# A change to a kernel

A Trainium2 kernel in raw Bass. Each change is traced through the code before it is run; then its result is given, and at the end why.

## The inputs

From the reference program:

~~~python
D_MODEL = 1024
BATCH = 1
SEQ = 512
DEPTH = 2
GRID_W = 64
CTX_LEN = 256
HEAD_DIM = 64
D_MIX = D_MODEL
A_HEADS = D_MIX // (2 * HEAD_DIM)
A_DIM = A_HEADS * HEAD_DIM
B_Q_HEADS = D_MIX // (2 * HEAD_DIM)
B_KV_HEADS = max(1, B_Q_HEADS // 4)
B_Q_DIM = B_Q_HEADS * HEAD_DIM
B_KV_DIM = B_KV_HEADS * HEAD_DIM
C_HEADS = D_MIX // HEAD_DIM
C_DIM = C_HEADS * HEAD_DIM
EVEN_SPLITS = (3 * A_DIM, A_DIM, A_HEADS, A_HEADS, A_HEADS, A_HEADS, B_Q_DIM, B_KV_DIM, B_KV_DIM)
IN_EVEN = sum(EVEN_SPLITS)
IN_ODD = 3 * C_DIM
SHORT_CONV = 3
DELTA_CHUNK = 64
Q_BLOCK = 128
NA_ROWS_MAX = 8
NA_COLS = 16
ROPE_THETA = 10000.0
N_EXPERTS = 16
EXPERT_FF = D_MODEL
EC_CAPACITY = 2
N_EVEN = (DEPTH + 1) // 2
N_ODD = DEPTH // 2
EPS = 1e-6
F32 = jnp.float32
kernel_name = 'hybrid_deltanet_gqa_natten_ecmoe_dit'
~~~

The reference program's inputs, by name, type and shape:

~~~text
x: float32 [1, 512, 1024]
c: float32 [1, 1024]
ctx: float32 [1, 256, 1024]
c_ctx: float32 [1024]
ada_w: float32 [2, 1024, 6144]
ada_b: float32 [2, 6144]
ln1_g: float32 [2, 1024]
ln2_g: float32 [2, 1024]
even_w_in: float32 [1, 1024, 2848]
even_conv_w: float32 [1, 3, 1536]
even_a_log: float32 [1, 2, 8]
even_dt_bias: float32 [1, 2, 8]
even_out_norm_g: float32 [1, 64]
even_q_norm_g: float32 [1, 64]
even_k_norm_g: float32 [1, 64]
even_w_out: float32 [1, 1024, 1024]
odd_w_in: float32 [1, 1024, 3072]
odd_rpb: float32 [1, 16, 15, 31]
odd_w_out: float32 [1, 1024, 1024]
router_w: float32 [2, 1024, 16]
expert_w_gate: float32 [2, 16, 1024, 1024]
expert_w_up: float32 [2, 16, 1024, 1024]
expert_w_down: float32 [2, 16, 1024, 1024]
final_norm_g: float32 [1024]
~~~

## The kernel

This version passes the check below. Parts that the changes do not touch are left out, as marked.

~~~python
from contextlib import ExitStack
import numpy as np
import concourse.bass as bass
from concourse import mybir
from concourse.alu_op_type import AluOpType as ALU
ACT = mybir.ActivationFunctionType
AX = mybir.AxisListType.X
F32 = mybir.dt.float32
P = 128
D = 1024
KT = D // P
CTX, LAT = 256, 512
TOK = CTX + LAT
CT, LT = CTX // P, LAT // P
NT = CT + LT
HD = 64
AH = 8
OH = 16
NE = 16
# ... lines 20 to 24 left out
LO = CTX + PADL
# ... lines 26 to 30 left out
def host_constants():
# ... lines 32 to 41 left out
    base = np.concatenate([np.eye(P, dtype=np.float32), np.ones((P, P), np.float32),
                           np.tile(np.arange(1, 65, dtype=np.float32), (P, 1)),
# ... lines 44 to 50 left out
def bias_windows(rpb):
    q, wi = np.meshgrid(np.arange(128), np.arange(256), indexing="ij")
    out = []
    for j in (0, 1, 3):
        qc, qr = 16 * j + q // 8, q % 8
        kc, kr = 16 * j - 8 + wi // 8, wi % 8
        first = np.clip(qc - 8, 0, 48)
# ... lines 58 to 60 left out
    return np.ascontiguousarray(np.stack(out), dtype=np.float32)
def paired(m):
    return m.reshape(KT // 2, P, 2, -1).transpose(0, 2, 1, 3).reshape(D, -1)
def lay_out(a):
# ... lines 65 to 68 left out
    perm = np.concatenate([np.arange(64) + 64 * h for h in (0, 4, 1, 5, 2, 6, 3, 7)])
# ... lines 70 to 77 left out
    d = dict(
# ... lines 79 to 82 left out
        wrest=tiles(c(np.concatenate([w[:, 2592:2848], w[:, 2048:2080]], 1)), 2),
        wq=tiles(c(w[:, 2080:2592][:, perm]), 2), wz=tiles(c(w[:, 1536:2048]), 2),
        wconv=c(w[:, :1536].reshape(KT, P, CONV_TILES, P).transpose(2, 1, 0, 3).reshape(CONV_TILES, P, KT * P)),
# ... lines 86 to 92 stand in the diff
        wout1=a["odd_w_out"][0], fin_g=a["final_norm_g"], bias=bias_windows(a["odd_rpb"][0]),
    )
# ... lines 95 to 98 left out
        self.eng, self.sem, self.count = eng, sem, 0
# ... lines 100 to 109 left out
def bc(ap, shape):
    return ap.broadcast_to(shape)
def build(nc, t, out):
    ctx = ExitStack()
    with ctx:
        def sb(name, words):
            return ctx.enter_context(nc.sbuf_tensor(name + "_sb", [P, words], F32))
        def sem(name):
            return ctx.enter_context(nc.semaphore(name))
        ps = ctx.enter_context(nc.psum_tensor("ps", [P, 8, 512], F32))
        hs = sb("h", NT * D)
        H = hs[:, :].rearrange("p (t d) -> p t d", t=NT)
# ... lines 122 to 124 left out
        IDENT, ONES, SLOT, PIDX = base_t[:, 0:P], base_t[:, P:2 * P], base_t[:, 256:320], base_t[:, 320:321]
# ... lines 126 to 137 left out
        EPSC, ONE = eps_t[:, 0:1], eps_t[:, 1:2]
# ... lines 139 to 141 left out
        def region(first, words, pattern=None, **kw):
            assert first + words <= WORK, (first, words, WORK)
            ap = work[:, first:first + words]
            return ap.rearrange(pattern, **kw) if pattern else ap
# ... lines 146 to 153 left out
        def add(kind, *args):
            stream.append((kind, args))
            return len(stream) - 1
        def landed(pe, u):
            pe.wait_ge(w_land[u % RING], 16 * (u // RING + 1 + (3 * NPAIR if u >= U_MOE[0] else 0)))
            return ring[:, u % RING, :]
# ... lines 160 to 166 left out
        rows_ok = sem("rows_ok")
# ... lines 168 to 173 left out
        ROWS = rows_t[:, :].rearrange("p (r n) -> p r n", r=3)
# ... lines 175 to 182 left out
        def ada_at(l, n):
            return U_GATE0 + n - 32 if l == 0 and n >= 32 else U_ADA[l] + n
        def ada_matmuls(pe, l, n, bank):
            _, r, k, i = ada_unit(l, n)
            w = landed(pe, ada_at(l, n))
            for a in range(2):
                q = 2 * (i // 3) + a
                mm = pe.matmul(ps[32 * q:32 * q + 32, bank, :], sT[:, k, :], w[:, a * 512:(a + 1) * 512],
                               start=(k == 0), stop=(k == KT - 1))
            mm.then_inc(w_free, 1)
# ... lines 193 to 214 left out
        def ada_rows_dve(dve, l, r, bank):
            if r == 0:
                dve.wait_ge(ada1_in if l else rows_in, 16)
            dve.wait_ge(w_free, ada_at(l, 16 * r + 15) + 1)
            nc.vector.tensor_tensor(ROWS[:, r, :], ps[:, bank, :], ROWS[:, r, :], ALU.add).then_inc(rows_ok, 1)
# ... lines 220 to 248 left out
        def norm_act(act, n, tiles, junk, ctx_too, w, A, ready):
# ... lines 250 to 258 left out
            nc.scalar.activation(stat_t[:, 8 + tiles[0]:8 + NT], stat_t[:, tiles[0]:NT], ACT.Sqrt,
                                 bias=EPSC, scale=1.0 / D).then_inc(rt_ok, 1)
# ... lines 261 to 269 left out
        def norm_dve(dve, n, tiles, xn, w, A, by_column=False):
# ... lines 271 to 281 left out
            for k in range(KT):
                dve.wait_ge(tr_ok, KT * runs + k + 1)
                dst, src = A[:, k, LO:LO + LAT], ps[:, 2 * (k % 2), :]
                if by_column:
                    dst = dst.rearrange("p (c r) -> p r c", r=8)
                    src = src.rearrange("p (r c) -> p r c", r=8)
                nc.vector.tensor_scalar(dst, src, AT[:, w, 0, k:k + 1], modT[:, 0, 3 * w, k:k + 1],
                                        ALU.mult, ALU.add).then_inc(am_ok, 1)
        def norm_pe(pe, n, tiles, xn, ctx_too):
            runs, tiles0, ctx0 = before(n)
            pe.wait_ge(xn_ok, tiles0 + len(tiles))
            for k in range(KT):
# ... lines 294 to 297 left out
                for tt in tiles:
                    bank, col = (2 * (k % 2) + 1, tt * P) if tt < CT else (2 * (k % 2), (tt - CT) * P)
                    tr = pe.transpose(ps[:, bank, col:col + P], xn[:, tt, cols(k)], IDENT)
                tr.then_inc(tr_ok, 1)
# ... lines 302 to 305 left out
        A = region(0, KT * AW, "p (k t) -> p k t", k=KT)
# ... lines 307 to 309 left out
        VB = region(11008, NT * P, "p (t n) -> p t n", t=NT)
# ... lines 311 to 314 left out
            return region(15232 + 96 * n, words)
        LA, TMPG, TMPE = small(0), small(1), small(2)
# ... lines 317 to 328 stand in the diff
        SQJ = region(28360, 1280, "p (b n) -> p b n", b=2)
        ROWT = region(29640, TOK)
        DTB, ALOG = region(30408, 16), region(30424, 16)
# ... lines 332 to 337 stand in the diff
        U_BLK = []
        for b in range(3):
            U_BLK.append(len(stream))
            for k2 in range(4):
                add("blk", b, k2)
# ... lines 343 to 351 left out
        U_OUT0 = len(stream)
# ... lines 353 to 357 left out
            "g_mm", "g_act", "g_diff", "g_ek", "g_tr", "g_rowT", "g_rows"))
        bsq_ok, bss_ok, brt_ok, bqk_ok, bqt_mm, bqt_dve, bqt_act = (sem(n) for n in (
# ... lines 360 to 366 stand in the diff
        def proj_pe(pe):
# ... lines 368 to 391 left out
        def proj_act(act):
            for j in range(NT, 3 * NT):
                tt = j % NT
                projected(act, j // NT, tt)
                if j < 2 * NT:
                    nc.scalar.copy(QKB[:, tt, 0:512], ps[:, j % 4, :]).then_inc(tp_act, 1)
# ... lines 398 to 442 left out
        def gates_pe(pe):
# ... lines 444 to 454 left out
            for tt in range(NT):
                tr = pe.transpose(ps[0:32, 5 + tt // 4, tt % 4 * P:(tt % 4 + 1) * P],
# ... lines 457 to 469 left out
        def bnorm_dve(dve, step):
            for tt in range(NT):
                dve.wait_ge(bsq_ok, tt + 1)
                nc.vector.tensor_reduce(SS[:, tt * 10:tt * 10 + 10], SQJ[:, tt % 2, :].rearrange(
                    "p (h d) -> p h d", d=HD), AX, ALU.add).then_inc(bss_ok, 1)
# ... lines 475 to 477 left out
            for tt in range(NT):
# ... lines 479 to 495 left out
                nc.vector.tensor_tensor(x2, T[2], T[3], ALU.add).then_inc(bqk_ok, 1)
        def btrans_pe(pe):
            for tt in range(NT):
# ... lines 499 to 502 left out
                if tt >= 2:
                    pe.wait_ge(bqt_dve, tt - 1)
                    pe.wait_ge(bqt_act, tt - 1)
                for c in range(5):
# ... lines 507 to 621 stand in the diff
        QKVT = region(20900, NT * 3 * 512, "p (t n) -> p t n", t=NT)
        cv_zero, cv_x, cv_c, cv_s, cv_tr, cv_outd, cv_outa, cv_xc = (sem(n) for n in (
            "cv_zero", "cv_x", "cv_c", "cv_s", "cv_tr", "cv_outd", "cv_outa", "cv_step"))
        def conv_pe(pe):
            def back(c):
# ... lines 627 to 631 left out
                for tt in range(NT):
                    bank, col = (b, (tt - CT) * P) if tt >= CT else (b + 1, tt * P)
                    tr = pe.transpose(ps[:, bank, col:col + P], CC[:, c % 3, tt * P:(tt + 1) * P], IDENT)
                tr.then_inc(cv_tr, 1)
            for c in range(CONV_TILES):
# ... lines 637 to 640 left out
                for k in range(KT):
                    pe.matmul(ps[:, b + 1, 0:CTX], w[:, k, :], A[:, k, 0:CTX], start=(k == 0), stop=(k == KT - 1))
# ... lines 643 to 645 left out
                    back(c - 2)
# ... lines 647 to 653 stand in the diff
            for c in range(CONV_TILES + 3):
                if c < CONV_TILES:
# ... lines 656 to 659 left out
                    nc.scalar.copy(XS[:, c % 2, 2 + CTX:2 + TOK], ps[:, 2 * (c % 2), :]).then_inc(cv_x, 1)
                if 1 <= c <= CONV_TILES:
# ... lines 662 to 666 left out
                    nc.scalar.activation(CC[:, m % 3, CTX:TOK], CV[:, m % 2, CTX + 1:TOK + 1], ACT.Silu).then_inc(cv_s, 1)
                    if c == CONV_TILES - 1:
                        dnorm_roots_act(act)
                if c >= 3:
                    m = c - 3
                    act.wait_ge(cv_tr, m + 1)
                    nc.scalar.copy(QKVT[:, 0:CT, m * P:(m + 1) * P],
                                   ps[:, 5 + 2 * (m % 2), 0:CTX].rearrange("p (t n) -> p t n", n=P)).then_inc(cv_outa, 1)
                if c == CONV_TILES - 2:
# ... lines 676 to 682 stand in the diff
            last.then_inc(cv_zero, 1)
            for c in range(CONV_TILES + 2):
                if c < CONV_TILES:
# ... lines 686 to 691 left out
                    nc.vector.scalar_tensor_tensor(y, x[:, 2:n + 2], CW[:, c, 2:3], y, ALU.mult, ALU.add).then_inc(cv_c, 1)
# ... lines 693 to 709 left out
        def heads(first, n=P):
# ... lines 711 to 724 left out
        S = region(30504, 1024, "p (d q n) -> p d q n", d=2, q=4)
# ... lines 726 to 745 left out
        (dn_e, dn_rb, dn_t, dn_kt, dn_qt, dn_rm, dn_eye, dn_v, dn_wd, dn_lp, dn_la, dn_ld, dn_cp, dn_cd, dn_ktl, dn_ok, dn_ra) = (
            sem("dn_" + n) for n in "e rb t kt qt rm eye v wd lp la ld cp cd ktl ok ra".split())
        GT_, V32_, G64_, VAB_ = range(4)
        def lp(stage, g, t_, d=1):
            return 12 * g + ((t_ + 1, 2 + t_ + 1)[stage] if stage < G64_ else 4 * (stage - 1) + 2 * t_ + d + 1)
# ... lines 751 to 758 left out
        def cp(what, i):
            first = 5 * i if first_of(i) else 5 * i - 2
# ... lines 761 to 1177 left out
        def dn_dve(dve, step):
            prep_dve(dve, 0, step)
            inverse = Inverse(dve, 0, step)
            inverse.end()
            for g in range(2):
                prep_dve(dve, g + 1, step)
                inverse = Inverse(dve, g + 1, step)
# ... lines 1185 to 1192 left out
        def eye_pool(pool, g):
# ... lines 1194 to 1198 left out
            first = flat[:, 0:32]
# ... lines 1200 to 1215 left out
        def keys_pool(pool, i):
            tt, d = ORDER[i]
            if first_of(i):
                g = [lo for lo, _ in RUNS].index(i)
                pool.wait_ge(dn_la, lv(VAB_, g, 1))
                if g == 2:
                    pool.wait_ge(dn_ld, lv2(VAB_, 1))
# ... lines 1223 to 1225 left out
            nc.gpsimd.tensor_tensor(KTL[:, i % 2], k, col(v4(EK)[:, tt, d, :]), ALU.mult).then_inc(dn_ktl, 1)
        def zero_pool(first):
            nc.gpsimd.memset(ring_t[:, first * 1024:(first + 4) * 1024], 0.0).then_inc(dn_zero, 1)
        def dn_pool(pool):
# ... lines 1230 to 1244 left out
            pool.wait_ge(dn_lp, lp(G64_, 1, 1, 1))
            zero_pool(4)
# ... lines 1247 to 1255 stand in the diff
                tt, d = PREP[n]
                if n == 11:
                    sp.wait_ge(dn_lp, lp(V32_, 0, 1))
# ... lines 1259 to 1284 left out
            sp.wait_ge(dn_la, lv(VAB_, 0, 1))
            for i in range(FIRST):
# ... lines 1287 to 1299 stand in the diff
                if tt == 0:
                    act.wait_ge(dn_ok, len(ORDER))
                if tt >= 2:
                    act.wait_ge(head_ss, NT + tt - 1)
                nc.scalar.activation(OJ[:, tt % 2, :], YC[:, tt, 0:512], ACT.Square).then_inc(head_sq, 1)
            act.wait_ge(head_ss, 2 * NT)
            nc.scalar.activation(OSS[:, 1, :], OSS[:, 0, :], ACT.Sqrt, bias=EPSC, scale=1.0 / HD).then_inc(head_rt, 1)
        def gated_dve(dve, step):
            for tt in range(NT):
                dve.wait_ge(head_sq, NT + tt + 1)
                nc.vector.tensor_reduce(OSS[:, 0, tt * 8:tt * 8 + 8], OJ[:, tt % 2, :].rearrange("p (h d) -> p h d", d=HD),
                                        AX, ALU.add).then_inc(head_ss, 1)
            dve.wait_ge(head_rt, 2)
            step(nc.vector.reciprocal(OSS[:, 2, :], OSS[:, 1, :]))
            zs = ZS.rearrange("p t (h d) -> p (t h) d", d=HD)
            step(nc.vector.tensor_tensor(zs, zs, bc(GO.unsqueeze(1), [P, NT * 8, HD]), ALU.mult))
            for tt in range(NT):
                o = YC[:, tt, 0:512].rearrange("p (h d) -> p h d", d=HD)
                step(nc.vector.tensor_tensor(o, o, bc(OSS[:, 2, tt * 8:tt * 8 + 8].unsqueeze(2), [P, 8, HD]), ALU.mult))
# ... lines 1319 to 1325 stand in the diff
                for tt in range(NT):
                    bank, col = (2 * (k % 2) + 1, tt * P) if tt < CT else (2 * (k % 2), (tt - CT) * P)
# ... lines 1328 to 1341 stand in the diff
                if j >= 4:
                    pe.wait_ge(ok_sem, base + j - 3)
                c = ycols(tt)
                for k in range(KT):
                    w = landed(pe, u0 + k)
                    mm = pe.matmul(ps[:, 4 + j % 4, :], c(k), w[:, half * 512:half * 512 + 512],
                                   start=(k == 0), stop=(k == KT - 1))
                    if j == 2 * len(tiles) - 1:
                        mm.then_inc(w_free, 1)
                if j < 2 * len(tiles) - 1:
                    mm.then_inc(mm_sem, 1)
        def outproj_dve(dve, u0, tiles, mm_sem, prod_sem, ok_sem, w, PROD, base=0):
            n = 2 * len(tiles)
            for j in range(n + 1):
                if j < n:
                    tt, half = tiles[j // 2], j % 2
# ... lines 1358 to 1364 left out
                if j >= 1:
                    tt, half = tiles[(j - 1) // 2], (j - 1) % 2
                    dve.wait_ge(ok_sem, base + j)
                    hh = H[:, tt, half * 512:half * 512 + 512]
                    nc.vector.tensor_tensor(hh, hh, PROD[:, (j - 1) % 4, :], ALU.add).then_inc(prod_sem, 1)
# ... lines 1370 to 1374 left out
        HID, HIDC = region(7680, D), region(8704, 512)
# ... lines 1376 to 1380 left out
        LG, AFF = (region(28800 + 96 * i, 96, "p (t e) -> p t e", t=NT) for i in range(2))
        MX = region(29088, 24, "p (w t) -> p w t", w=4)
        XG, XGC = region(13312, D), region(14336, D)
# ... lines 1384 to 1392 left out
        AFFC = region(30040, CT * 48, "p (t e) -> p t e", t=CT)
# ... lines 1394 to 1417 left out
        def pick_pe(pe, l):
# ... lines 1419 to 1423 left out
            for i, tt in enumerate(tiles_of(l)):
# ... lines 1425 to 1428 left out
                tr = pe.transpose(ps[:, 6 + tt // 4, tt % 4 * P:tt % 4 * P + P], LT4[:, tt, :], IDENT)
# ... lines 1430 to 1531 left out
        def turned(l, p):
            return 2 * p + 1 if l == 0 else 2 * NPAIR + p + 1
# ... lines 1534 to 1675 left out
        def moe_pool(pool, l):
            def at(picks):
# ... lines 1678 to 1709 left out
        def expert_rows(sp, l, p, i):
            name = ("expert_w_gate", "expert_w_up", "expert_w_down")[i // 8]
            src = t[name][l].rearrange("(q e) (k r j) n -> q e k r (j n)", e=2, r=P, j=2)
            to, land = place(i)
            src = src[p, i % 2, i // 2 % 4, :, :].rearrange("q r n -> (q r) n")
# ... lines 1715 to 1750 left out
        RB = region(29696, 2 * 512, "p (b n) -> p b n", b=2)
        YR = QO
# ... lines 1753 to 1762 stand in the diff
            return m * P if m < CT else CTX + (m - CT) * P
# ... lines 1764 to 1806 left out
        def oproj_act(act):
            for c in range(KT):
                act.wait_ge(w_free, U_OQ + c + 1)
                nc.scalar.activation(QO[:, c, :], ps[:, c % 4, :], ACT.Copy, scale=HD ** -0.5).then_inc(o_ac, 1)
            for i, m in enumerate(VTILES):
                if m != EDGE:
                    act.wait_ge(o_vmm, 2 * i + 2)
                    nc.scalar.copy(VO[:, m, 512:1024], ps[:, 2 * (i % 2) + 1, :]).then_inc(o_ac, 1)
                else:
                    act.wait_ge(w_free, U_OV + KT)
                    nc.scalar.copy(VO[0:64, EDGE, 512:1024], ps[0:64, 2 * (i % 2) + 1, :])
                    nc.scalar.copy(VO[64:128, CT, 512:1024], ps[64:128, 2 * (i % 2) + 1, :]).then_inc(o_ac, 1)
        def oproj_dve(dve):
# ... lines 1820 to 1828 left out
            for i, m in enumerate(VTILES):
                dve.wait_ge(o_vmm, 2 * i + 1)
                if m != EDGE:
                    nc.vector.tensor_copy(VO[:, m, 0:512], ps[:, 2 * (i % 2), :]).then_inc(o_da, 1)
# ... lines 1833 to 1846 stand in the diff
                    for e in range(2):
                        mm = pe.matmul(ps[:, b + e, col:col + 256], QO[half(e), c, j * P:(j + 1) * P],
# ... lines 1849 to 1864 stand in the diff
                    m = i if i < 2 else CT + j + i - 2
                    for e in range(2):
                        mm = pe.matmul(ps[half(e), 6 + c % 2, j * P:(j + 1) * P],
                                       VO[:, m, (2 * c + e) * HD:(2 * c + e + 1) * HD],
                                       OPT[:, n % 2, e, i * P:(i + 1) * P], start=(i == 0), stop=(i == 3))
# ... lines 1870 to 1882 stand in the diff
                c, j = n // LT, n % LT
                turn(n, 0)
                if j == 1 and c >= 1:
                    spread(c - 1, n)
                if n + 2 < UNITS:
                    scores(n + 2)
# ... lines 1889 to 1917 stand in the diff
                loc = ps[:, b:b + 2, CTX:512]
                nc.vector.tensor_tensor(loc, loc, BIAS[:, c % 2, kind, :].rearrange("p (e n) -> p e n", e=2), ALU.add) \
# ... lines 1920 to 1926 stand in the diff
                if j == 0 and c >= 1:
                    inverse(c - 1)
                if j == 3 and c >= 1:
                    heads_out(c - 1)
            turned(UNITS - 1)
            inverse(KT - 1)
# ... lines 1933 to 1953 stand in the diff
                                         accum_out=OSUM[:, 2 * n + e:2 * n + e + 1]).then_inc(gq_exp, 1)
                if n >= 1:
                    turned(n - 1)
                if j == 1 and c >= 1:
                    spread(c - 1)
            turned(UNITS - 1)
            spread(KT - 1)
        def odd_pe(pe):
# ... lines 1962 to 1967 left out
            def ycols(tt):
                pe.wait_ge(gq_o, R0 + KT)
                return lambda k: YR[:, k, (tt - CT) * P:(tt - CT + 1) * P]
            outproj_pe(pe, U_OUT1, list(range(CT, NT)), ycols, op_mm, op_ok, OP0)
        def odd_dve(dve, step):
# ... lines 1973 to 1980 left out
            dve.wait_ge(op_x, OP0 + 2 * LT)
# ... lines 1982 to 2048 left out
        def _(sp):
# ... lines 2050 to 2066 left out
            sp.wait_ge(all_out, 16 * LT)
        @block.tensor
        def _(pe):
# ... lines 2070 to 2079 left out
            for n in range(36, 48):
                ada_matmuls(pe, 0, n, 4)
            pe.wait_ge(g_act, 1)
            pe.wait_ge(g_rowT, 1)
# ... lines 2084 to 2098 stand in the diff
            odd_pe(pe)
            norm_pe(pe, "n2_1", range(CT, NT), XM, False)
# ... lines 2101 to 2161 left out
            final_act(act)
        @block.gpsimd
# ... lines 2164 to 2170 stand in the diff
            pool.dma_start(rows_t[:, :], t["adab"][1]).then_inc(ada1_in, 16)
# ... lines 2172 to 2178 stand in the diff
            pool.wait_ge(w_free, U_MOE[0])
            pool.dma_start(WR, t["router"][0].rearrange("p (k e) -> p k e", k=KT)).then_inc(mo["wr"], 16)
            moe_pool(pool, 0)
            odd_pool(pool)
            pool.wait_ge(op_mm, OP0)
# ... lines 2184 to 2196 left out
~~~

## The check

Each version is built for the chip and then run in the instruction-level simulator with its race detector on. The run must end, and the outputs must be finite and agree with the reference within bounds. A version can fail by a data race, a semaphore race, a deadlock, NaN or inf, wrong values, a read of memory that it has not written, or a refusal by the build. The simulator fills memory that was never written with NaN and refuses most reads of bytes that still belong to an earlier tile. The race detector takes semaphore waits and drains, with what follows from them, as order. Queue order serves between TensorE's matmuls and transposes, except in the row-tile case below; on another engine it does not order a compute instruction's write after an earlier compute instruction's read, whatever the distance. It also counts as data races, when nothing orders them, two engines on one PSUM bank and 32-partition quadrant, reads included; two matmuls from different row tiles of one tiling mode into one bank and quadrant; and two Pool instructions in which different Q7 cores both read or both write the same 16 partitions, the cores being counted from each operand's start partition. A wait on an engine's compute instruction covers its earlier compute instructions. Most reads of SBUF or PSUM bytes last written under another tensor's name are refused, padding included.

## Change 1, to the kernel above

~~~diff
--- before.py
+++ after.py
@@ -86,7 +86,7 @@
         cw=c(a["even_conv_w"][0].reshape(3, CONV_TILES, P).transpose(2, 1, 0).reshape(P, -1)),
         dt_bias=c(a["even_dt_bias"][0].reshape(16)), a_log=c(a["even_a_log"][0].reshape(16)),
         go=c(a["even_out_norm_g"][0]), gq=c(a["even_q_norm_g"][0]), gk=c(a["even_k_norm_g"][0]),
-        wout0=a["even_w_out"][0],
+        wout0=c(a["even_w_out"][0][np.concatenate([np.arange(512), 512 + perm])]),
         router=c(np.stack([paired(r) for r in a["router_w"]]).reshape(2, KT, P, 16).transpose(0, 2, 1, 3).reshape(2, P, -1)),
         expert_w_gate=a["expert_w_gate"], expert_w_up=a["expert_w_up"], expert_w_down=a["expert_w_down"],
         oq=chan(odd[:, 0:1024]), ok=chan(odd[:, 1024:2048]), wv=c(odd[:, 2048:]),
@@ -317,12 +317,13 @@
         EG, EK, EGL, GLAST = small(3), small(4), small(5), small(6)
         SS, RS = small(7, 192), region(16096, 104)
         RSUM = RS[:, 0:48]
-        NEGM = RS[:, 48:50]
+        NEGM = RS[:, 48:52]
         RINV = RS[:, 56:104]
-        QTP = region(16200, 8 * TOK, "p (s t) -> p s t", s=8)
+        QT = region(16200, 4 * TOK, "p (c t) -> p c t", c=4)
+        PB = region(19272, 4 * TOK, "p (b e n) -> p b e n", b=2, e=2)
         KTB = region(22344, TOK)
-        PB = region(23112, 2 * TOK, "p (b n) -> p b n", b=2)
-        PT = region(24648, 2 * TOK, "p (b n) -> p b n", b=2)
+        PT = region(23112, 4 * TOK, "p (b e n) -> p b e n", b=2, e=2)
+        RBG = region(26440, 2 * 512, "p (b n) -> p b n", b=2)
         ROPE = region(26184, 256, "p (t w c) -> p t w c", t=LT, w=2)
         RTMP = region(26440, 4 * 320, "p (w n) -> p w n", w=4)
         GAIN = region(27720, 640)
@@ -332,6 +333,7 @@
         GO = region(30440, 64)
         CW = region(30504, CONV_TILES * 3, "p (c w) -> p c w", w=3)
         YC = H
+        YT = region(0, KT * TOK, "p (k t) -> p k t", k=KT)
         U_ADA = [0, 0]
         for n in range(32):
             add("ada", 0, n)
@@ -360,7 +362,7 @@
             "bsq_ok", "bss_ok", "brt_ok", "bqk_ok", "bqt_mm", "bqt_dve", "bqt_act"))
         gq_s, gq_max, gq_exp, gq_tr, gq_pta, gq_ptd, gq_pv, gq_o, gq_rinv = (sem(n) for n in (
             "gq_s", "gq_max", "gq_exp", "gq_tr", "gq_pta", "gq_ptd", "gq_pv", "gq_o", "gq_rinv"))
-        qtp_zero, qtp_load = sem("qtp_zero"), sem("l0_rows_in")
+        qtp_load = sem("l0_rows_in")
         WIDTH = [REST, 512, 512]
         def tok_cols(tt):
             return tt * P if tt < CT else LO + (tt - CT) * P
@@ -507,115 +509,181 @@
                     tr = pe.transpose(ps[:, b + c // 4, c % 4 * P:(c % 4 + 1) * P], QKB[:, tt, c * P:(c + 1) * P], IDENT)
                 tr.then_inc(bqt_mm, 1)
         def btrans_dve(dve):
-            dve.wait_ge(qtp_zero, 1)
             for tt in range(NT):
                 dve.wait_ge(bqt_mm, tt + 1)
-                nc.vector.tensor_copy(QTP[0:64, 0::2, tt * P:(tt + 1) * P],
-                                      ps[0:64, 2 * (tt % 2), :].rearrange("p (s n) -> p s n", s=4)).then_inc(bqt_dve, 1)
+                nc.vector.tensor_copy(QT[:, :, tt * P:(tt + 1) * P],
+                                      ps[:, 2 * (tt % 2), :].rearrange("p (c n) -> p c n", c=4)).then_inc(bqt_dve, 1)
         def btrans_act(act):
-            act.wait_ge(qtp_zero, 1)
             for tt in range(NT):
                 act.wait_ge(bqt_mm, tt + 1)
-                nc.scalar.copy(QTP[64:128, 1::2, tt * P:(tt + 1) * P],
-                               ps[64:128, 2 * (tt % 2), :].rearrange("p (s n) -> p s n", s=4))
                 nc.scalar.copy(KTB[:, tt * P:(tt + 1) * P], ps[:, 2 * (tt % 2) + 1, 0:P]).then_inc(bqt_act, 1)
-        ITEMS = 8 * NT
-        def keys(n):
-            return CTX if n // 8 < CT else TOK
+        PAIRS = 4 * NT
+        hd_r, hd_rb, gq_half = sem("hd_r"), sem("hd_rb"), sem("gq_half")
+        def half(e):
+            return slice(64 * e, 64 * e + 64)
+        def short(n):
+            return n // 4 < CT
+        def exps(n, j=None):
+            return 2 * n + max(n - 4 * CT, 0) + (j or 0)
+        SCORES = ps[:, 0:3, :].rearrange("p b n -> p (b n)")
         def gqa_pe(pe):
             pe.wait_ge(bqt_dve, NT)
             pe.wait_ge(bqt_act, NT)
             def scores(n):
-                if n >= 2:
-                    pe.wait_ge(gq_exp, n - 1)
-                b, q = 2 * (n % 2), QTP[:, n % 8, n // 8 * P:(n // 8 + 1) * P]
-                mm = pe.matmul(ps[:, b, 0:min(512, keys(n))], q, KTB[:, 0:min(512, keys(n))], start=True, stop=True)
-                if keys(n) > 512:
-                    mm = pe.matmul(ps[:, b + 1, 0:keys(n) - 512], q, KTB[:, 512:keys(n)], start=True, stop=True)
+                if n >= 1:
+                    pe.wait_ge(gq_exp, exps(n))
+                tt, c = n // 4, n % 4
+                if short(n):
+                    parts = [(0, 0, 0, CTX), (1, 2, 0, CTX)]
+                else:
+                    parts = [(0, 0, 0, 512), (1, 1, 0, 256), (1, 2, 256, 512), (0, 1, 512, 256)]
+                for e, bank, first, width in parts:
+                    col = 256 if (e, bank) == (1, 1) else 0
+                    if (e, bank) == (0, 1):
+                        pe.wait_ge(gq_half, n - 4 * CT + 1)
+                    mm = pe.matmul(ps[:, bank, col:col + width], QT[half(e), c, tt * P:(tt + 1) * P],
+                                   KTB[half(e), first:first + width], start=True, stop=True)
+                    if (e, bank) == (1, 1):
+                        mm.then_inc(gq_half, 1)
                 mm.then_inc(gq_s, 1)
+            def turn(n):
+                for e in range(2):
+                    pe.wait_ge(gq_exp, exps(n, e + 1))
+                    if n >= 1:
+                        pe.wait_ge((gq_ptd, gq_pta)[e], n)
+                    for i in range(2 if short(n) else 4):
+                        tr = pe.transpose(ps[:, 3 + e, i * P:(i + 1) * P], PB[:, n % 2, e, i * P:(i + 1) * P], IDENT)
+                    tr.then_inc(gq_tr, 1)
+                if short(n):
+                    return
+                pe.wait_ge(gq_exp, exps(n, 3))
+                if n % 4 == 0:
+                    pe.wait_ge(hd_rb, n // 4)
+                for e in range(2):
+                    for i in range(2):
+                        tr = pe.transpose(ps[:, 5, (2 * e + i) * P:(2 * e + i + 1) * P],
+                                          PB[:, n % 2, e, (4 + i) * P:(5 + i) * P], IDENT)
+                tr.then_inc(gq_tr, 1)
             def values(n):
-                nk, kv = keys(n) // P, n % 2
+                tt, c, nk = n // 4, n % 4, CT if short(n) else NT
+                pe.wait_ge(gq_ptd, n + 1)
                 pe.wait_ge(gq_pta, n + 1)
-                pe.wait_ge(gq_ptd, n + 1)
+                if c == 0 and tt >= 1:
+                    pe.wait_ge(gq_o, tt)
+                for i in range(nk):
+                    for e in range(2):
+                        mm = pe.matmul(ps[half(e), 6, c * P:(c + 1) * P], VB[:, i, e * HD:(e + 1) * HD],
+                                       PT[:, n % 2, e, i * P:(i + 1) * P], start=(i == 0), stop=(i == nk - 1))
+                mm.then_inc(gq_pv, 1)
+            def spread(tt):
+                pe.wait_ge(gq_rinv, tt + 1)
+                pe.wait_ge(gq_ptd, 4 * tt + 4)
+                for c in range(4):
+                    for e in range(2):
+                        i = 8 * tt + 2 * c + e
+                        mm = pe.matmul(ps[half(e), 5, c * P:(c + 1) * P], bc(RINV[:, i:i + 1], [P, HD]), IDENT,
+                                       start=True, stop=True)
+                mm.then_inc(hd_r, 1)
+            scores(0)
+            for n in range(PAIRS):
+                if n + 1 < PAIRS:
+                    scores(n + 1)
+                turn(n)
+                if n >= 1:
+                    values(n - 1)
                 if n % 8 == 0 and n >= 8:
-                    pe.wait_ge(gq_o, n // 8)
-                for c in range(nk):
-                    mm = pe.matmul(ps[:, 6, n % 8 * HD:(n % 8 + 1) * HD], PT[:, n % 2, c * P:(c + 1) * P],
-                                   VB[:, c, kv * HD:(kv + 1) * HD], start=(c == 0), stop=(c == nk - 1))
-                mm.then_inc(gq_pv, 1)
-            scores(0)
-            for n in range(ITEMS):
-                if n + 1 < ITEMS:
-                    scores(n + 1)
-                pe.wait_ge(gq_exp, n + 1)
-                if n >= 1:
-                    pe.wait_ge(gq_pta, n)
-                    pe.wait_ge(gq_ptd, n)
-                nk = keys(n) // P
-                for c in range(nk):
-                    bank, col = (4 + c // 4, c % 4 * P) if nk > 2 else (4 + c, 0)
-                    tr = pe.transpose(ps[:, bank, col:col + P], PB[:, n % 2, c * P:(c + 1) * P], IDENT)
-                tr.then_inc(gq_tr, 1)
-                if n % 16 == 0 and n >= 16:
-                    pe.wait_ge(rows_ok, 3 + n // 16)
+                    pe.wait_ge(rows_ok, 3 + n // 8)
                 if n == 0:
                     pe.wait_ge(g_act, 1)
                     pe.wait_ge(g_rowT, 1)
-                ada_matmuls(pe, 1, n, 7)
-                if n >= 1:
-                    values(n - 1)
-            values(ITEMS - 1)
+                landed(pe, ada_at(1, 2 * n))
+                landed(pe, ada_at(1, 2 * n + 1))
+                ada_matmuls(pe, 1, 2 * n, 7)
+                ada_matmuls(pe, 1, 2 * n + 1, 7)
+                if n % 4 == 3:
+                    spread(n // 4)
+            values(PAIRS - 1)
         def gqa_dve(dve, step):
-            def copy_p(n):
-                dve.wait_ge(gq_tr, n + 1)
+            def maxima(n):
+                dve.wait_ge(gq_s, n + 1)
+                if n >= 2:
+                    dve.wait_ge(gq_exp, exps(n - 1))
+                for e in range(2):
+                    i = 2 * (n % 2) + e
+                    src = ps[:, 2 * e, 0:CTX] if short(n) else SCORES[:, TOK * e:TOK * e + TOK]
+                    nc.vector.tensor_reduce(NEGM[:, i:i + 1], src, AX, ALU.max, negate=True).then_inc(gq_max, 1)
+            def turned(n):
+                dve.wait_ge(gq_tr, exps(n, 1))
                 if n >= 2:
                     dve.wait_ge(gq_pv, n - 1)
-                m = 512 if keys(n) > CTX else P
-                nc.vector.tensor_copy(PT[:, n % 2, 0:m], ps[:, 4, 0:m]).then_inc(gq_ptd, 1)
-            def tile_out(tt):
-                dve.wait_ge(gq_exp, 8 * tt + 8)
-                nc.vector.reciprocal(RINV[:, 8 * tt:8 * tt + 8], RSUM[:, 8 * tt:8 * tt + 8]).then_inc(gq_rinv, 1)
-                dve.wait_ge(gq_rinv, tt + 1)
-                dve.wait_ge(gq_pv, 8 * tt + 8)
-                nc.vector.tensor_tensor(
-                    YC[:, tt, 512:1024].rearrange("p (e s d) -> p s e d", e=2, d=HD),
-                    ps[:, 6, :].rearrange("p (s e d) -> p s e d", e=2, d=HD),
-                    bc(RINV[:, 8 * tt:8 * tt + 8].rearrange("p (s e) -> p s e", e=2).unsqueeze(3), [P, 4, 2, HD]),
-                    ALU.mult).then_inc(gq_o, 1)
-            for n in range(ITEMS + 1):
-                if n < ITEMS:
-                    dve.wait_ge(gq_s, n + 1)
-                    if n >= 2:
-                        dve.wait_ge(gq_exp, n - 1)
-                    nc.vector.tensor_reduce(NEGM[:, n % 2:n % 2 + 1],
-                                            ps[:, 2 * (n % 2):2 * (n % 2) + 2, :].rearrange("p b n -> p (b n)")[:, 0:keys(n)],
-                                            AX, ALU.max, negate=True).then_inc(gq_max, 1)
-                if n >= 1:
-                    copy_p(n - 1)
-                if n >= 9 and n % 8 == 1:
-                    tile_out(n // 8 - 1)
-                if n >= 1 and n % 16 == 0:
-                    ada_rows_dve(dve, 1, n // 16 - 1, 7)
-            tile_out(NT - 1)
+                if short(n):
+                    nc.vector.tensor_copy(PT[:, n % 2, 0, 0:CTX], ps[:, 3, 0:CTX]).then_inc(gq_ptd, 1)
+                else:
+                    nc.vector.tensor_copy(PT[:, n % 2, 0, 0:512], ps[:, 3, :])
+                    dve.wait_ge(gq_tr, exps(n, 3))
+                    nc.vector.tensor_copy(PT[:, n % 2, :, 512:TOK], ps[:, 5, :].rearrange("p (e n) -> p e n", e=2))                         .then_inc(gq_ptd, 1)
+            def inverse(tt):
+                dve.wait_ge(gq_exp, exps(4 * tt + 4))
+                sums = RSUM[:, 8 * tt:8 * tt + 8]
+                if tt >= CT:
+                    late = sums.rearrange("p (c e) -> p c e", e=2)[:, :, 0]
+                    step(nc.vector.tensor_tensor(late, late, RINV[:, 8 * tt:8 * tt + 8].rearrange("p (c e) -> p c e", e=2)[:, :, 0],
+                                                 ALU.add))
+                nc.vector.reciprocal(RINV[:, 8 * tt:8 * tt + 8], sums).then_inc(gq_rinv, 1)
+            def heads_out(tt):
+                dve.wait_ge(hd_rb, tt + 1)
+                dve.wait_ge(gq_pv, 4 * tt + 4)
+                nc.vector.tensor_tensor(YC[:, tt, 512:1024], ps[:, 6, :], RBG[:, tt % 2, :], ALU.mult).then_inc(gq_o, 1)
+            maxima(0)
+            for n in range(PAIRS):
+                if n + 1 < PAIRS:
+                    maxima(n + 1)
+                if n % 4 == 3:
+                    inverse(n // 4)
+                if n % 8 == 0 and n >= 8:
+                    ada_rows_dve(dve, 1, n // 8 - 1, 7)
+                turned(n)
+                if n % 4 == 0 and n >= 4:
+                    heads_out(n // 4 - 1)
+            ada_rows_dve(dve, 1, 2, 7)
+            heads_out(NT - 1)
         def gqa_act(act):
-            for n in range(ITEMS + 1):
-                if n < ITEMS:
-                    act.wait_ge(gq_max, n + 1)
-                    if n >= 2:
-                        act.wait_ge(gq_tr, n - 1)
-                    nc.scalar.activation(PB[:, n % 2, 0:keys(n)],
-                                         ps[:, 2 * (n % 2):2 * (n % 2) + 2, :].rearrange("p b n -> p (b n)")[:, 0:keys(n)],
-                                         ACT.Exp, bias=NEGM[:, n % 2:n % 2 + 1],
-                                         accum_out=RSUM[:, n:n + 1]).then_inc(gq_exp, 1)
-                if n >= 1:
-                    m = n - 1
-                    act.wait_ge(gq_tr, m + 1)
-                    if m >= 2:
-                        act.wait_ge(gq_pv, m - 1)
-                    if keys(m) > CTX:
-                        nc.scalar.copy(PT[:, m % 2, 512:768], ps[:, 5, 0:256]).then_inc(gq_pta, 1)
-                    else:
-                        nc.scalar.copy(PT[:, m % 2, P:2 * P], ps[:, 5, 0:P]).then_inc(gq_pta, 1)
+            def exponentials(n):
+                if n >= 2:
+                    act.wait_ge(gq_tr, exps(n - 1))
+                i, at = 2 * (n % 2), 2 * n
+                if short(n):
+                    for e in range(2):
+                        act.wait_ge(gq_max, at + e + 1)
+                        nc.scalar.activation(PB[:, n % 2, e, 0:CTX], ps[:, 2 * e, 0:CTX], ACT.Exp, bias=NEGM[:, i + e:i + e + 1],
+                                             accum_out=RSUM[:, at + e:at + e + 1]).then_inc(gq_exp, 1)
+                    return
+                act.wait_ge(gq_max, at + 1)
+                nc.scalar.activation(PB[:, n % 2, 0, 0:512], ps[:, 0, :], ACT.Exp, bias=NEGM[:, i:i + 1],
+                                     accum_out=RSUM[:, at:at + 1]).then_inc(gq_exp, 1)
+                act.wait_ge(gq_max, at + 2)
+                nc.scalar.activation(PB[:, n % 2, 1, :], SCORES[:, TOK:2 * TOK], ACT.Exp, bias=NEGM[:, i + 1:i + 2],
+                                     accum_out=RSUM[:, at + 1:at + 2]).then_inc(gq_exp, 1)
+                nc.scalar.activation(PB[:, n % 2, 0, 512:TOK], ps[:, 1, 0:256], ACT.Exp, bias=NEGM[:, i:i + 1],
+                                     accum_out=RINV[:, at:at + 1]).then_inc(gq_exp, 1)
+            def turned(n):
+                act.wait_ge(gq_tr, exps(n, 2))
+                if n >= 2:
+                    act.wait_ge(gq_pv, n - 1)
+                width = CTX if short(n) else 512
+                nc.scalar.copy(PT[:, n % 2, 1, 0:width], ps[:, 4, 0:width]).then_inc(gq_pta, 1)
+            def inverses(tt):
+                act.wait_ge(hd_r, tt + 1)
+                if tt >= 2:
+                    act.wait_ge(gq_o, tt - 1)
+                nc.scalar.copy(RBG[:, tt % 2, :], ps[:, 5, :]).then_inc(hd_rb, 1)
+            exponentials(0)
+            for n in range(PAIRS):
+                if n + 1 < PAIRS:
+                    exponentials(n + 1)
+                turned(n)
+                if n % 4 == 3:
+                    inverses(n // 4)
         XS = region(16200, 2 * XW, "p (b n) -> p b n", b=2)
         CV = region(16200 + 2 * XW, 2 * XW, "p (b n) -> p b n", b=2)
         CC = region(7168, 3 * TOK, "p (b n) -> p b n", b=3)
@@ -647,7 +715,7 @@
             back(CONV_TILES - 2)
             back(CONV_TILES - 1)
         def conv_act(act):
-            act.wait_ge(gq_pv, ITEMS)
+            act.wait_ge(gq_pv, PAIRS)
             act.wait_ge(gq_o, NT)
             act.wait_ge(g_rows, 16)
             act.wait_ge(cv_zero, 1)
@@ -676,7 +744,7 @@
                     dnorm_act(act)
         def conv_dve(dve):
             step = Chain(dve, cv_xc)
-            dve.wait_ge(gq_pv, ITEMS)
+            dve.wait_ge(gq_pv, PAIRS)
             dve.wait_ge(g_rows, 16)
             for g in (0, 1 + CTX, XW - 1):
                 last = nc.vector.memset(XS[:, :, g:g + 1], 0.0)
@@ -1247,9 +1315,16 @@
             levels_pool(pool, 2)
             for i in range(6, 12):
                 keys_pool(pool, i)
+        yb_in = sem("yb_in")
+        def grouped_turned(sp):
+            sp.wait_ge(dn_lp, lp(VAB_, 2, 1, 1))
+            sp.wait_ge(gq_o, NT)
+            for tt in range(NT):
+                sp.dma_start(YT[:, 0:4, tt * P:(tt + 1) * P], YC[:, tt, 512:1024].rearrange("p (c n) -> p c n", c=4)) \
+                    .then_inc(yb_in, 16)
         def dn_sync(sp):
             sp.wait_ge(w_free, U_CONV + CONV_TILES)
-            sp.wait_ge(gq_pv, ITEMS)
+            sp.wait_ge(gq_pv, PAIRS)
             sp.dma_start(AMASK, t["masks"].rearrange("p (d n) -> p d n", d=2)).then_inc(dn_masks, 16)
             sp.wait_ge(g_rows, 16)
             def decay(n):
@@ -1287,13 +1362,14 @@
                 back(i)
             spill_group(2)
             for i in range(FIRST, 12):
+                if i == 8:
+                    grouped_turned(sp)
                 back(i)
             sp.wait_ge(dn_cp, cp("x", 11))
         og_ok, yt_tr, yt_ok, yt_oka, h_back, op_mm, op_ok, op_x = (sem(n) for n in (
             "og_ok", "yt_tr", "yt_ok", "yt_oka", "h_back", "op_mm", "op_ok", "op_x"))
         OJ = region(6400, 1024, "p (b n) -> p b n", b=2)
         OSS = region(7424, 3 * 48, "p (w n) -> p w n", w=3)
-        YT = region(0, KT * TOK, "p (k t) -> p k t", k=KT)
         PROD = region(16200, 4 * 512, "p (b n) -> p b n", b=4)
         def gated_act(act):
             for tt in range(NT):
@@ -1319,7 +1395,7 @@
                 nc.vector.tensor_tensor(YC[:, tt, 0:512], YC[:, tt, 0:512], ZS[:, tt, :], ALU.mult).then_inc(og_ok, 1)
         def yt_pe(pe):
             pe.wait_ge(og_ok, NT)
-            for k in range(KT):
+            for k in range(4):
                 if k >= 2:
                     pe.wait_ge(yt_ok, k - 1)
                     pe.wait_ge(yt_oka, k - 1)
@@ -1328,14 +1404,14 @@
                     tr = pe.transpose(ps[:, bank, col:col + P], YC[:, tt, k * P:(k + 1) * P], IDENT)
                 tr.then_inc(yt_tr, 1)
         def yt_dve(dve):
-            for k in range(KT):
+            for k in range(4):
                 dve.wait_ge(yt_tr, k + 1)
-                nc.vector.tensor_copy(YT[:, k, CTX:TOK], ps[:, 2 * (k % 2), :]).then_inc(yt_ok, 1)
+                nc.vector.tensor_copy(YT[:, 4 + k, CTX:TOK], ps[:, 2 * (k % 2), :]).then_inc(yt_ok, 1)
         def yt_act(act):
             act.wait_ge(og_ok, NT)
-            for k in range(KT):
+            for k in range(4):
                 act.wait_ge(yt_tr, k + 1)
-                nc.scalar.copy(YT[:, k, 0:CTX], ps[:, 2 * (k % 2) + 1, 0:CTX]).then_inc(yt_oka, 1)
+                nc.scalar.copy(YT[:, 4 + k, 0:CTX], ps[:, 2 * (k % 2) + 1, 0:CTX]).then_inc(yt_oka, 1)
         def outproj_pe(pe, u0, tiles, ycols, mm_sem, ok_sem, base=0):
             for j in range(2 * len(tiles)):
                 tt, half = tiles[j // 2], j % 2
@@ -1753,10 +1829,10 @@
         OSUM, OINV, ONEG = region(30720, 64), region(30784, 64), region(30848, 4)
         FING = region(31100, D)
         o_da, o_ac, o_vmm = (sem(n) for n in ("o_da", "o_ac", "o_vmm"))
-        oa_add, oa_r, oa_rb = (sem("oa_" + n) for n in "add r rb".split())
+        oa_add = sem("oa_add")
         o_bias = [sem(f"o_bias{s}") for s in range(2)]
         UNITS = KT * LT
-        G0, R0 = ITEMS, NT
+        G1, G2, GX, R0 = PAIRS, 2 * PAIRS, exps(PAIRS), NT
         VTILES = [0, 1, 3, 4, 5, 6]
         EDGE = VTILES[-1]
         def v_cols(m):
@@ -1833,14 +1909,12 @@
                 else:
                     nc.vector.tensor_copy(VO[0:64, EDGE, 0:512], ps[0:64, 2 * (i % 2), :])
                     nc.vector.tensor_copy(VO[64:128, CT, 0:512], ps[64:128, 2 * (i % 2), :]).then_inc(o_da, 1)
-        def half(e):
-            return slice(64 * e, 64 * e + 64)
         def oatt_pe(pe):
             pe.wait_ge(o_da, KT + len(VTILES))
             pe.wait_ge(o_ac, KT + len(VTILES))
             def scores(n):
                 if n >= 2:
-                    pe.wait_ge(gq_exp, G0 + 2 * n - 2)
+                    pe.wait_ge(gq_exp, GX + 2 * n - 2)
                 c, j = n // LT, n % LT
                 b = 2 * (n % 2)
                 for first, col in ((0, 0), (CTX + j * P, CTX)):
@@ -1849,16 +1923,16 @@
                                        KO[half(e), c, first:first + 256], start=True, stop=True)
                 mm.then_inc(gq_s, 1)
             def turn(n, e):
-                pe.wait_ge(gq_exp, G0 + 2 * n + e + 1)
+                pe.wait_ge(gq_exp, GX + 2 * n + e + 1)
                 if n >= 1:
-                    pe.wait_ge((gq_ptd, gq_pta)[e], G0 + n)
+                    pe.wait_ge((gq_ptd, gq_pta)[e], G1 + n)
                 for i in range(4):
                     tr = pe.transpose(ps[:, 4 + e, i * P:(i + 1) * P], OP[:, n % 2, e, i * P:(i + 1) * P], IDENT)
                 tr.then_inc(gq_tr, 1)
             def values(n):
                 c, j = n // LT, n % LT
-                pe.wait_ge(gq_ptd, G0 + n + 1)
-                pe.wait_ge(gq_pta, G0 + n + 1)
+                pe.wait_ge(gq_ptd, G1 + n + 1)
+                pe.wait_ge(gq_pta, G1 + n + 1)
                 if j == 0 and c >= 2:
                     pe.wait_ge(gq_o, R0 + c - 1)
                 for i in range(4):
@@ -1870,13 +1944,13 @@
                 mm.then_inc(gq_pv, 1)
             def spread(c, n):
                 pe.wait_ge(gq_rinv, R0 + c + 1)
-                pe.wait_ge(gq_pta, G0 + n)
+                pe.wait_ge(gq_pta, G1 + n)
                 for j in range(LT):
                     for e in range(2):
                         i = 8 * c + 2 * j + e
                         mm = pe.matmul(ps[half(e), 5, j * P:(j + 1) * P], bc(OINV[:, i:i + 1], [P, HD]), IDENT,
                                        start=True, stop=True)
-                mm.then_inc(oa_r, 1)
+                mm.then_inc(hd_r, 1)
             scores(0)
             scores(1)
             for n in range(UNITS):
@@ -1889,29 +1963,29 @@
                 if n >= 1:
                     values(n - 1)
                 if j == 1 and c >= 1:
-                    pe.wait_ge(oa_rb, c)
+                    pe.wait_ge(hd_rb, R0 + c)
                 turn(n, 1)
             values(UNITS - 1)
             spread(KT - 1, UNITS)
         def oatt_dve(dve, step):
             def turned(n):
-                dve.wait_ge(gq_tr, G0 + 2 * n + 1)
+                dve.wait_ge(gq_tr, GX + 2 * n + 1)
                 if n >= 2:
-                    dve.wait_ge(gq_pv, G0 + n - 1)
+                    dve.wait_ge(gq_pv, G1 + n - 1)
                 nc.vector.tensor_copy(OPT[:, n % 2, 0, :], ps[:, 4, :]).then_inc(gq_ptd, 1)
             def inverse(c):
-                dve.wait_ge(gq_exp, G0 + 8 * c + 8)
+                dve.wait_ge(gq_exp, GX + 8 * c + 8)
                 nc.vector.reciprocal(OINV[:, 8 * c:8 * c + 8], OSUM[:, 8 * c:8 * c + 8]).then_inc(gq_rinv, 1)
             def heads_out(c):
-                dve.wait_ge(oa_rb, c + 1)
-                dve.wait_ge(gq_pv, G0 + LT * c + LT)
+                dve.wait_ge(hd_rb, R0 + c + 1)
+                dve.wait_ge(gq_pv, G1 + LT * c + LT)
                 nc.vector.tensor_tensor(YR[:, c, :].rearrange("p (r x) -> p x r", r=8),
                                         ps[:, 6 + c % 2, :].rearrange("p (x r) -> p x r", r=8),
                                         RB[:, c % 2, :].rearrange("p (x r) -> p x r", r=8), ALU.mult).then_inc(gq_o, 1)
             for n in range(UNITS):
                 c, j = n // LT, n % LT
                 kind = (0, 1, 1, 2)[j]
-                dve.wait_ge(gq_s, G0 + n + 1)
+                dve.wait_ge(gq_s, G1 + n + 1)
                 if j == 0:
                     dve.wait_ge(o_bias[c % 2], 16 * (c // 2 + 1))
                 b = 2 * (n % 2)
@@ -1920,7 +1994,7 @@
                     .then_inc(oa_add, 1)
                 dve.wait_ge(oa_add, n + 1)
                 if n >= 2:
-                    dve.wait_ge(gq_exp, G0 + 2 * n - 2)
+                    dve.wait_ge(gq_exp, GX + 2 * n - 2)
                 nc.vector.tensor_reduce(ONEG[:, b:b + 2], ps[:, b:b + 2, :], AX, ALU.max, negate=True).then_inc(gq_max, 1)
                 if n >= 1:
                     turned(n - 1)
@@ -1933,21 +2007,21 @@
             heads_out(KT - 1)
         def oatt_act(act):
             def turned(n):
-                act.wait_ge(gq_tr, G0 + 2 * n + 2)
+                act.wait_ge(gq_tr, GX + 2 * n + 2)
                 if n >= 2:
-                    act.wait_ge(gq_pv, G0 + n - 1)
+                    act.wait_ge(gq_pv, G1 + n - 1)
                 nc.scalar.copy(OPT[:, n % 2, 1, :], ps[:, 5, :]).then_inc(gq_pta, 1)
             def spread(c):
-                act.wait_ge(oa_r, c + 1)
+                act.wait_ge(hd_r, R0 + c + 1)
                 if c >= 2:
                     act.wait_ge(gq_o, R0 + c - 1)
-                nc.scalar.copy(RB[:, c % 2, :], ps[:, 5, :]).then_inc(oa_rb, 1)
+                nc.scalar.copy(RB[:, c % 2, :], ps[:, 5, :]).then_inc(hd_rb, 1)
             act.wait_ge(w_free, U_OV + KT)
             for n in range(UNITS):
                 c, j = n // LT, n % LT
-                act.wait_ge(gq_max, G0 + n + 1)
+                act.wait_ge(gq_max, G2 + n + 1)
                 if n >= 2:
-                    act.wait_ge(gq_tr, G0 + 2 * n - 2)
+                    act.wait_ge(gq_tr, GX + 2 * n - 2)
                 for e in range(2):
                     b = 2 * (n % 2) + e
                     nc.scalar.activation(OP[:, n % 2, e, :], ps[:, b, :], ACT.Exp, bias=ONEG[:, b:b + 1],
@@ -2084,15 +2158,16 @@
             ada_gates_pe(pe, 0)
             btrans_pe(pe)
             gqa_pe(pe)
-            pe.wait_ge(gq_exp, ITEMS)
+            pe.wait_ge(gq_exp, exps(PAIRS))
             pe.wait_ge(gq_o, NT)
             pe.wait_ge(rows_ok, 3 + 3)
             conv_pe(pe)
             dn_pe(pe)
             yt_pe(pe)
-            pe.wait_ge(yt_ok, KT)
-            pe.wait_ge(yt_oka, KT)
-            outproj_pe(pe, U_OUT0, list(range(NT)), lambda tt: lambda k: YT[:, k, tt * P:(tt + 1) * P], op_mm, op_ok)
+            pe.wait_ge(yt_ok, 4)
+            pe.wait_ge(yt_oka, 4)
+            pe.wait_ge(yb_in, 16 * NT)
+            outproj_pe(pe, U_OUT0, list(range(NT)), lambda tt: lambda k: YT[:, (k + 4) % KT, tt * P:(tt + 1) * P], op_mm, op_ok)
             norm_pe(pe, "n2_0", range(NT), XM, True)
             pick_pe(pe, 0)
             moe_pe(pe, 0, U_MOE[0])
@@ -2164,7 +2239,6 @@
         def _(pool):
             nc.gpsimd.memset(sT_t[:, :], 0.0).then_inc(sT_zero, 1)
             pool.wait_ge(am_ok, KT)
-            nc.gpsimd.memset(QTP, 0.0).then_inc(qtp_zero, 1)
             pool.wait_ge(rows_ok, 3)
             pool.wait_ge(modT_mm, 1)
             pool.wait_ge(gate_mm, 4)
@@ -2172,7 +2246,8 @@
             pool.wait_ge(g_rowT, 1)
             pool.dma_start(gb_rows, ROWT[0:32, :]).then_inc(g_rows, 16)
             dn_pool(pool)
-            pool.wait_ge(yt_tr, KT)
+            pool.wait_ge(yt_tr, 4)
+            pool.wait_ge(yb_in, 16 * NT)
             pool.dma_start(H[:, 0:CT, :], t["ctx"].rearrange("(t p) d -> p t d", p=P)).then_inc(h_back, 16)
             pool.dma_start(H[:, CT:NT, :], t["x"].rearrange("(t p) d -> p t d", p=P)).then_inc(h_back, 16)
             pool.wait_ge(gate_ok, 4)
~~~

### Trace

**Step 1. Hunks in order.**
- `wout0`: rows 512 and up reordered by `perm`.
- Regions: `NEGM` 4 words; `QT`, new `PB`, new `PT`, `RBG` replace `QTP` and the old `PB`/`PT`. `YT` is declared earlier.
- Semaphores: `qtp_zero`, `oa_r`, `oa_rb` go; `hd_r`, `hd_rb`, `gq_half`, `yb_in` come.
- `btrans_*`: DVE copies the full Q block, ACT only K.
- `gqa_pe/dve/act`: 24 pairs replace 48 items; banks 0-2 scores, 3-5 turns, 5 also spread, 6 values, 7 ada.
- conv and dn waits: `PAIRS`.
- `grouped_turned`: six SP DMAs from `YC` into `YT[:, 0:4]`.
- `yt_*`: four tiles into `YT[:, 4 + k]`.
- Odd attention: `G1, G2, GX`, shared `hd_r/hd_rb`.
- PE body and Pool: waits changed, memset removed.

**Step 2. Regions.** `QT` is 16200 to 19272, `PB` 19272 to 22344, `KTB` to 23112, `PT` 23112 to 26184, where `ROPE` begins. `RBG` is 26440 to 27464, over `RTMP` and below `GAIN` at 27720. Is `RTMP` still in use when ACT writes `RBG`? ACT waits `hd_r`, after PE waited `bqt_dve, NT`, which follows the whole rope phase. `RS` holds 104 words: sums 0:48, `NEGM` 48:52, `RINV` 56:104. No overlap.

**Step 3. Transposes without the zero fill.** `QT[:, :, ...]` gets all 128 partitions from bank 2*(tt%2), and ACT reads the other bank. Every `QT` cell that a score reads is written, and `gqa_pe` waits for both counters at 6. The removed `qtp_zero` also carried `am_ok`. PE's `bqt_mm` follows DVE's norm in DVE order, so the writes remain behind it.

**Step 4. Score banks and row tiles.** A short pair writes bank 0 from rows 0-63 and bank 2 from rows 64-127. A long pair writes (0, bank 0), (1, bank 1, col 256), (1, bank 2), then (0, bank 1, col 0). Do two row tiles meet in bank 1? `pe.wait_ge(gq_half, n - 4 * CT + 1)` asks 1 at n=8 and 16 at n=23, and one increment comes per long pair on the (1,1) matmul. The later `start` clears bits, not data, as the Trainium skill's PSUM page states. The next pair waits `exps(n)`: 2 at n=1, 16 at n=8, 19 at n=9, 61 at n=23, meaning every exponential of the preceding pair. `SCORES[:, 768:1536]` is bank 1 from 256 plus bank 2, which is keys 0-255 then 256-767.

**Step 5. DVE against ACT on scores.** DVE takes e=0 (banks 0 and 1), then e=1 (banks 1 and 2). After the first maximum, ACT reads only bank 0. It waits `at + 2` before touching banks 1 or 2. In a short pair DVE's second read is bank 2 and ACT's first is bank 0. So the bank × quadrant rule on the PSUM page is respected. `NEGM` slots are reused after `exps(n - 1)`, which covers pair n-2.

**Step 6. Turns.** `gq_tr` gains 2 per short pair and 3 per long, the same as `exps`. Bank 3 is freed by `gq_ptd, n`, bank 4 by `gq_pta, n`. DVE's long copy takes banks 3 and 5 before its single `gq_ptd`. `PB[n%2]` is rewritten after `exps(n-1)` turns; `PT[n%2]` after `gq_pv, n - 1`, so values(n-2) is done. values(n) waits both copies.

**Step 7. Bank 5 shared with spread.** spread(0) at n=3 waits `gq_rinv` 1 and `gq_ptd` 4. Short turns return before the `hd_rb` wait, so can spread(1) at n=7 overwrite bank 5 while ACT still copies spread(0)? turn(5) waits `gq_pta` 5, ACT's turned(4), which follows `inverses(0)` on ACT, and a wait covers earlier instructions. That orders it. At n=8, 12, 16 and 20 `hd_rb` 2, 3, 4, 5 stands before the third turn.

**Step 8. Sums.** For a long pair, the tail sum goes to `RINV[:, 2n]`. `inverse(tt)` waits `exps(4tt+4)`: 8, 16, 28, up to 64. It adds even entries under `step`, then takes the reciprocal. `spread` reads entry 8tt+2c+e, matching RSUM's 2n+e. The stationary is 64 columns of one value and the moving operand the identity, giving 1/sum per query column on both halves.

**Step 9. Values and heads out.** Bank 6 uses 64-partition halves, so interleaved groups sit in different quadrants. values(4tt) waits `gq_o` tt; values(4) at n=5 needs heads_out(0), issued by DVE at n=4 after values(3) and `hd_rb` 1. `RBG` slot reuse waits `gq_o, tt - 1`.

**Step 10. Cycles.** At n=8 PE: scores(9) needs 19 exponentials, which ACT issues at its n=7 after maxima(8), DVE's n=7. The third turn needs `hd_rb` 2, ACT's end of n=7, which needs spread(1), PE's n=7. DVE at n=8 takes maxima(9), then `ada_rows_dve` for r=0, whose unit 15 ran at PE n=7; PE asks `rows_ok` 4 only after. At n=16 it is r=1 and 5. The last is r=2 after the loop, and PE later asks 6. The two `landed` calls look one unit ahead; `zero_pool(4)` shows at least eight ring slots. No cycle.

**Step 11. Handing over to conv.** DVE's halo and CV writes cross `QT` and the first words of `PB`; `gq_pv, PAIRS` follows all their PE reads. QKVT covers `RBG`; ACT waits `gq_o, NT`, and DVE's own writes wait for PE's conv turns, which follow PE's `gq_o` wait.

**Step 12. Channel order.** `QT` tile c holds heads c and c+4, with KV heads 0 and 1 on the halves. `YC[:, tt, 512:]` is now channel-by-token, and the DMA puts it in tile c. `(k + 4) % KT` gives tiles 4-7 for weight rows 0-511 and 0-3 for rows 512 on, permuted by `512 + perm`. Consistent.

**Step 13. The early DMA.** It writes words 0 to 3072 while dn still runs. Sources are final by `gq_o, NT`. The destination is guarded by `dn_lp` ≥ 36, the last level of group 2, and follows conv through `w_free`. The users of these words during the later scan are in omitted lines; so is `FIRST`, which must be at most 8 for the call to happen. PE and Pool both wait `yb_in` 96, six DMAs of 16. Pool reloads H only after that and `yt_tr` 4.

**Step 14. Odd layer offsets.** `exps(24)` = 48+16 = 64 = `GX`, equal to the `gq_exp` and `gq_tr` totals. `gq_max` totals 48 = `G2`; `gq_s`, `gq_pv`, `gq_ptd`, `gq_pta` total 24 = `G1`; `hd_r`, `hd_rb`, `gq_rinv`, `gq_o` total 6 = `R0`. Each printed wait uses the right one. Semaphores grow by one net; the full count is not printed.

**Step 15. Weighing.** No printed line yields a fault. The riskiest access is the DMA into `YT[:, 0:4]` during the scan, closed as far as visible by `sp.wait_ge(dn_lp, lp(VAB_, 2, 1, 1))`; a race with an unseen scan buffer is the leading alternative. Bank 5 between spreads is closed by `gq_pta`. The forecast is a pass.

Verdict before the run: it passes the check (chance of passing: 77 in 100).

### Result

The version passed the check. It also gave the right result on a Trainium2 chip.

## Why change 1 passed

A near version failed with a data race:

~~~text
PsumBankConflict: PSUM bank conflict (core 0): Activation READ(ps) and the earlier DVE READ(ps) both use PSUM bank 1, partitions 0-31, and nothing orders them: the earlier instruction is DVE instruction #146 and engine Activation is only synchronized with DVE instructions through #145.
Prior Instruction I-10725 : DVE TensorReduce out=[dt.float32@work_sb_set+16145:[[32161, 128], [1, 1]]] in=[dt.float32@ps_set+768:[[4096, 128], [1, 768]]] op=AluOpType.max axis=AxisListType.X negate=True  update:S[gq_max]++1
[cut]
~~~

From that version to this one (the hunks that bear on the fault; 13 others are left out):

~~~diff
--- before.py
+++ after.py
@@ -605,17 +608,27 @@
                 dve.wait_ge(gq_s, n + 1)
                 if n >= 2:
-                    dve.wait_ge(gq_exp, 2 * n - 2)
+                    dve.wait_ge(gq_exp, exps(n - 1))
                 for e in range(2):
                     i = 2 * (n % 2) + e
-                    nc.vector.tensor_reduce(NEGM[:, i:i + 1], SCORES[:, spread_cols(n, e)], AX, ALU.max, negate=True) \
-                        .then_inc(gq_max, 1)
+                    src = ps[:, 2 * e, 0:CTX] if short(n) else SCORES[:, TOK * e:TOK * e + TOK]
+                    nc.vector.tensor_reduce(NEGM[:, i:i + 1], src, AX, ALU.max, negate=True).then_inc(gq_max, 1)
             def turned(n):
-                dve.wait_ge(gq_tr, 2 * n + 1)
+                dve.wait_ge(gq_tr, exps(n, 1))
                 if n >= 2:
                     dve.wait_ge(gq_pv, n - 1)
-                nc.vector.tensor_copy(PT[:, n % 2, 0, 0:keys(n)], TURNED[:, spread_cols(n, 0)]).then_inc(gq_ptd, 1)
+                if short(n):
+                    nc.vector.tensor_copy(PT[:, n % 2, 0, 0:CTX], ps[:, 3, 0:CTX]).then_inc(gq_ptd, 1)
+                else:
+                    nc.vector.tensor_copy(PT[:, n % 2, 0, 0:512], ps[:, 3, :])
+                    dve.wait_ge(gq_tr, exps(n, 3))
+                    nc.vector.tensor_copy(PT[:, n % 2, :, 512:TOK], ps[:, 5, :].rearrange("p (e n) -> p e n", e=2))                         .then_inc(gq_ptd, 1)
             def inverse(tt):
-                dve.wait_ge(gq_exp, 8 * tt + 8)
-                nc.vector.reciprocal(RINV[:, 8 * tt:8 * tt + 8], RSUM[:, 8 * tt:8 * tt + 8]).then_inc(gq_rinv, 1)
+                dve.wait_ge(gq_exp, exps(4 * tt + 4))
+                sums = RSUM[:, 8 * tt:8 * tt + 8]
+                if tt >= CT:
+                    late = sums.rearrange("p (c e) -> p c e", e=2)[:, :, 0]
+                    step(nc.vector.tensor_tensor(late, late, RINV[:, 8 * tt:8 * tt + 8].rearrange("p (c e) -> p c e", e=2)[:, :, 0],
+                                                 ALU.add))
+                nc.vector.reciprocal(RINV[:, 8 * tt:8 * tt + 8], sums).then_inc(gq_rinv, 1)
             def heads_out(tt):
                 dve.wait_ge(hd_rb, tt + 1)
@@ -637,16 +650,27 @@
         def gqa_act(act):
             def exponentials(n):
-                for e in range(2):
-                    act.wait_ge(gq_max, 2 * n + e + 1)
-                    if n >= 2:
-                        act.wait_ge(gq_tr, 2 * (n - 2) + e + 1)
-                    i = 2 * (n % 2) + e
-                    nc.scalar.activation(PB[:, n % 2, e, 0:keys(n)], SCORES[:, spread_cols(n, e)], ACT.Exp,
-                                         bias=NEGM[:, i:i + 1], accum_out=RSUM[:, 2 * n + e:2 * n + e + 1]).then_inc(gq_exp, 1)
+                if n >= 2:
+                    act.wait_ge(gq_tr, exps(n - 1))
+                i, at = 2 * (n % 2), 2 * n
+                if short(n):
+                    for e in range(2):
+                        act.wait_ge(gq_max, at + e + 1)
+                        nc.scalar.activation(PB[:, n % 2, e, 0:CTX], ps[:, 2 * e, 0:CTX], ACT.Exp, bias=NEGM[:, i + e:i + e + 1],
+                                             accum_out=RSUM[:, at + e:at + e + 1]).then_inc(gq_exp, 1)
+                    return
+                act.wait_ge(gq_max, at + 1)
+                nc.scalar.activation(PB[:, n % 2, 0, 0:512], ps[:, 0, :], ACT.Exp, bias=NEGM[:, i:i + 1],
+                                     accum_out=RSUM[:, at:at + 1]).then_inc(gq_exp, 1)
+                act.wait_ge(gq_max, at + 2)
+                nc.scalar.activation(PB[:, n % 2, 1, :], SCORES[:, TOK:2 * TOK], ACT.Exp, bias=NEGM[:, i + 1:i + 2],
+                                     accum_out=RSUM[:, at + 1:at + 2]).then_inc(gq_exp, 1)
+                nc.scalar.activation(PB[:, n % 2, 0, 512:TOK], ps[:, 1, 0:256], ACT.Exp, bias=NEGM[:, i:i + 1],
+                                     accum_out=RINV[:, at:at + 1]).then_inc(gq_exp, 1)
             def turned(n):
-                act.wait_ge(gq_tr, 2 * n + 2)
+                act.wait_ge(gq_tr, exps(n, 2))
                 if n >= 2:
                     act.wait_ge(gq_pv, n - 1)
-                nc.scalar.copy(PT[:, n % 2, 1, 0:keys(n)], TURNED[:, spread_cols(n, 1)]).then_inc(gq_pta, 1)
+                width = CTX if short(n) else 512
+                nc.scalar.copy(PT[:, n % 2, 1, 0:width], ps[:, 4, 0:width]).then_inc(gq_pta, 1)
             def inverses(tt):
                 act.wait_ge(hd_r, tt + 1)
~~~

The tight spot is bank 1 in a long pair, which holds the last 256 keys of head 0 and the first 256 of head 1. DVE's second maximum, `SCORES[:, TOK * e:TOK * e + TOK]` with e=1, reads ps columns 768 to 1535, banks 1 and 2.

In the near version, the only wait of ACT on the maxima was `gq_max, 2 * n + e + 1`; its other wait, on `gq_tr`, concerns the turns of pair n-2. At e=0 it then read all 768 columns, bank 1 included, while that maximum could still be running. The message fits: the DVE TensorReduce reads `ps_set+768` over 768 columns, and its output at word 16145 is `NEGM` slot 1, so e=1 of an even pair. The ACT read is ordered through #145, not #146. Pair 8 is likely, being the first long one.

This version cuts head 0's exponential: `ps[:, 0, :]` comes after `at + 1`, and `ps[:, 1, 0:256]` stands behind `act.wait_ge(gq_max, at + 2)`. The third sum goes to `RINV` and is added in `inverse`. `exps` recounts `gq_exp` and `gq_tr`.

The rule is in the check, the message and the Trainium skill's PSUM page: two engines reading one bank and quadrant unordered collide, even on disjoint columns.

The trace in hindsight. Step 5 decided it: "After the first maximum, ACT reads only bank 0", with `at + 2` before banks 1 and 2, is exactly the order that the near version lacked. Step 4 closes the row-tile case with `gq_half`, and step 7 the shared bank 5. Recounted: `exps(9)` 19, `exps(23)` 61, `exps(PAIRS)` 64, `lp(VAB_, 2, 1, 1)` 36, semaphores up by one net.

Step 13 rested on omitted scan code and on `FIRST`; the run settles that no race or missing copy arises there. Step 14 left the semaphore total open, and the build accepted it. Step 10 inferred the ring size from `zero_pool(4)`, and step 3 took the norm's order from partly omitted lines; the pass settles both for the simulator.

To carry over. When two heads' scores are packed across a shared PSUM bank, list the banks of each engine's whole read, and check that the wait before it covers the other engine's last access to every one of them, reads included.
